# A change to a kernel

A Trainium2 kernel in raw Bass. Each change is traced through the code before it is run; then its result is given, and at the end why.

## The inputs

From the reference program:

~~~python
D_MODEL = 1024
BATCH = 1
SEQ = 256
DEPTH = 1
HEAD_DIM = 64
MOBA_HEADS = 8
SB_HEADS = 8
MOBA_WIDTH = MOBA_HEADS * HEAD_DIM
SB_WIDTH = SB_HEADS * HEAD_DIM
MOBA_BLOCK = 256
MOBA_TOPK = 3
MOBA_Q_CHUNK = 16
SB_Q_BLOCK = 128
MEM_TOKENS = 256
X_HEADS = 4
X_HEAD_DIM = 128
X_WIDTH = X_HEADS * X_HEAD_DIM
D_FF = 4 * D_MODEL
IN_COLS = 3 * MOBA_WIDTH + 3 * SB_WIDTH + 2 * D_MODEL
RMS_EPS = 1e-6
NEG = -1e30
kernel_name = "hybrid_moba_stickbreak_gated_block"
_drawn_inputs = setup_inputs
def setup_inputs(seed: int = 0) -> dict:
    key = jax.random.key(seed)
    ks = jax.random.split(key, 20)
    def w(k, shape, fan_in):
        return jax.random.normal(k, shape, jnp.float32) * (fan_in ** -0.5)
    def gain(k, shape):
        return 1.0 + 0.02 * jax.random.normal(k, shape, jnp.float32)
    L = DEPTH
    return {
        "x": jax.random.normal(ks[0], (BATCH, SEQ, D_MODEL), jnp.float32),
        "mem": jax.random.normal(ks[1], (BATCH, MEM_TOKENS, D_MODEL), jnp.float32),
        "g_mix": gain(ks[2], (L, D_MODEL)),
        "w_in": w(ks[3], (L, D_MODEL, IN_COLS), D_MODEL),
        "w_br_moba": w(ks[4], (L, MOBA_WIDTH, D_MODEL), MOBA_WIDTH),
        "w_br_sb": w(ks[5], (L, SB_WIDTH, D_MODEL), SB_WIDTH),
        "w_out": w(ks[6], (L, D_MODEL, D_MODEL), D_MODEL),
        "g_cross": gain(ks[7], (L, D_MODEL)),
        "g_mem": gain(ks[8], (L, D_MODEL)),
        "w_xq": w(ks[9], (L, D_MODEL, X_WIDTH), D_MODEL),
        "w_xkv": w(ks[10], (L, D_MODEL, 2 * X_WIDTH), D_MODEL),
        "w_xo": w(ks[11], (L, X_WIDTH, D_MODEL), X_WIDTH),
        "g_mlp": gain(ks[12], (L, D_MODEL)),
        "w_up": w(ks[13], (L, D_MODEL, D_FF), D_MODEL),
        "w_down": w(ks[14], (L, D_FF, D_MODEL), D_FF),
        "g_final": gain(ks[15], (D_MODEL,)),
    }
def setup_inputs(seed=0):
    import zlib
    import numpy as np
    out = dict(_drawn_inputs(seed))
    spreads = {}
    factors = {'g_mix': 5.273, 'g_cross': 8.0, 'g_mem': 8.0, 'g_mlp': 9.989, 'g_final': 8.056}
    for name, (base, spread) in spreads.items():
        noise = np.random.default_rng([zlib.crc32(name.encode()), seed]).standard_normal(out[name].shape)
        drawn = base * np.exp(spread * noise) if base else spread * noise
        out[name] = __import__('jax').numpy.asarray(drawn.astype(out[name].dtype))
    for name, factor in factors.items():
        out[name] = (out[name] * factor).astype(out[name].dtype)
    return out
~~~

## The kernel

This version passes the check below. Parts that the changes do not touch are left out, as marked.

~~~python
import concourse.bass as bass
from concourse import mybir
from contextlib import ExitStack
P = 128
def weight_chunks(width, xw, d, ff):
    qkv, at = 3 * width, {}
    cols = [("w_in", 0, 8, base + 256 * j, 256) for base in (0, qkv) for j in range(4)]
    cols += [("w_in", 4 * j, 4, base, 512) for base in (2 * width, qkv + 2 * width) for j in range(2)]
    at["gate"] = len(cols)
    cols += [("w_in", 0, 8, 2 * qkv + 256 * j, 256) for j in range(2 * d // 256)]
    mem_k = [("w_xkv", 0, 8, 256 * j, 256) for j in range(2)]
    mem_v = [("w_xkv", 4 * j, 4, xw, 512) for j in range(2)]
# ... lines 13 to 31 left out
def hybrid_layer(nc, x, head0, head, chunk1, chunk2, mem, memT, g_final, weights, ff, out):
# ... lines 33 to 38 left out
    HEADS, DH = 8, 64
    WIDTH = HEADS * DH
# ... lines 41 to 48 left out
    GATE0, BR0, OUT0, XQ0, XO0, UP0 = (at_chunk[n] for n in ("gate", "branch", "out", "xq", "xo", "up"))
# ... lines 50 to 72 left out
    with ctx:
        at = [(nc.sbuf_base + 31) // 32 * 32]
        def place(name, shape, dt=fp32, over=None):
# ... lines 76 to 78 left out
            offset = at[0] if over is None else over
            t = nc.alloc_sbuf_tensor_at(name, shape, dt, offset=offset)
            if over is None:
                at[0] += (size + 31) // 32 * 32
            return t, offset
        def sb(name, shape, dt=fp32, over=None):
            return place(name, shape, dt, over)[0]
        def skip_to(place_in_512):
            at[0] += (place_in_512 - at[0]) % 512
        def by_tokens(name, step, place_in_512):
            skip_to(place_in_512)
            return place(name, [P, KT, SEQ + step // 4], f32r)
        def sem(name):
            return ctx.enter_context(nc.semaphore(name))
        raw, o = place("raw", [P, RAW, CH])
        w_lo = sb("w_lo", [P, RAW, CH], f32r, over=o)
        w_hi = sb("w_hi", [P, RING, CH], f32r)
        res = sb("res", [P, TOK, D])
        hT_hi_all, _ = by_tokens("hT_hi", 0, 192)
        hT_hi = hT_hi_all[:, :, 0:SEQ]
        hT_lo_all, _ = by_tokens("hT_lo", 0, 320)
        hT_lo = hT_lo_all[:, :, 0:SEQ]
        skip_to(128)
        o = at[0]
        mT_hi_all, _ = by_tokens("mT_hi", 0, 192)
        mT_hi = mT_hi_all[:, :, 0:SEQ]
        mT_lo_all, _ = by_tokens("mT_lo", 0, 320)
        mT_lo = mT_lo_all[:, :, 0:SEQ]
        skip_to(128)
        t_hi = sb("t_hi", [P, 2, 4 * 512], f32r, over=o)
        qkT, o = place("qkT", [P, 16, SEQ])
        zeros = sb("zeros", [P, P], over=o)
        mixT_hi = sb("mixT_hi", [P, KT, SEQ], f32r, over=o)
        mixT_lo = sb("mixT_lo", [P, KT, SEQ], f32r, over=o + 8192)
        xqT = sb("xqT", [P, XH, SEQ], over=o)
        t_sum = sb("t_sum", [P, 2, 4 * 512], over=o)
        t_lo = sb("t_lo", [P, 2, 4 * 512], f32r, over=o)
        v_tok, o = place("v_tok", [P, TOK, 2 * WIDTH])
        mkT = sb("mkT", [P, XH, SEQ], over=o)
        mv_tok = sb("mv_tok", [P, TOK, XW], over=o + 4096)
        gfin = sb("gfin", [P, D], over=o)
        gateT, o = place("gateT", [P, 16, SEQ])
# ... lines 121 to 126 stand in the diff
        aT_lo_all, _ = by_tokens("aT_lo", 0, 320)
        aT_lo = aT_lo_all[:, :, 0:SEQ]
        skip_to(128)
        f_hi = sb("f_hi", [P, 2, 8 * P], f32r, over=o)
        f_lo = sb("f_lo", [P, 2, 8 * P], f32r, over=o + 8192)
        alibi, o = place("alibi", [P, HEADS, SEQ])
        mo_u = sb("mo_u", [P, 2, 384])
        mo_pT = sb("mo_pT", [P, 2, 384])
        sb_aT = sb("sb_aT", [P, 2, 384])
        sb_t, o_t = place("sb_t", [P, 2, 384])
        sp_hi = sb("sp_hi", [P, 2, 384], f32r, over=o_t)
        sb_sp, o_sp = place("sb_sp", [P, 2, 384])
        sp_lo = sb("sp_lo", [P, 2, 384], f32r, over=o_sp)
        gated_a = sb("gated_a", [P, 2, 512], over=o)
        gated_b = sb("gated_b", [P, 2, 512], over=o + 4096)
        x_p = sb("x_p", [P, XH, 512], over=o)
        x_pT = sb("x_pT", [P, XH, 512], over=o + 8192)
        relu = sb("relu", [P, 512], over=o)
        p1_copy = sb("p1_copy", [P, 512], over=o + 2048)
        forms = sb("forms", [P, 8 * P], over=o + 4096)
        scratch = sb("scratch", [P, 4, 512], over=o + 8192)
        v_form = sb("v_form", [P, 512], over=o + 16384)
        w_form = sb("w_form", [P, 512], over=o + 18432)
        gains_room, o = place("gains_room", [P, GAINS])
        HEAD = KT * 2 * SEQ
        head_all = sb("head_all", [P, HEAD + GAINS], over=o - 4 * HEAD)
        gT = head_all[:, HEAD:HEAD + GAINS]
        def head_tile(k):
            return head_all[:, 2 * SEQ * (KT - 1 - k):2 * SEQ * (KT - k)]
        ident = sb("ident", [P, P])
        neg_ones_r = sb("neg_ones_r", [P, P], f32r)
        neg_ones = neg_ones_r[:, :].bitcast(fp32)
        ident_r = sb("ident_r", [P, P], f32r)
        neg_tri_r = sb("neg_tri_r", [P, P], f32r)
        future_r = sb("future_r", [P, 2, P], f32r)
        rstd_diag = sb("rstd_diag", [P, SEQ])
        rstd_row = sb("rstd_row", [P, SEQ])
        mem_row = sb("mem_row", [P, SEQ])
        half = sb("half", [P, 2])
        neg_rstd = sb("neg_rstd", [P, 2])
        stat = sb("stat", [P, 5, 2])
        var = sb("var", [P, 5, 2])
        rstd = sb("rstd", [P, 5, 2])
        mo_max = sb("mo_max", [P, 4])
        mo_nmax = sb("mo_nmax", [P, 4])
        mo_sum = sb("mo_sum", [P, 4])
        mo_rsum = sb("mo_rsum", [P, 4])
        x3_ms = sb("x3_ms", [P, TOK, 2])
        x3_part = sb("x3_part", [P, TOK])
        x_scale = sb("x_scale", [P, 2])
        x_max = sb("x_max", [P, XH, 2])
        x_bias = sb("x_bias", [P, XH, 2])
        x_sum = sb("x_sum", [P, XH, 2])
        x_rsum = sb("x_rsum", [P, XH, 2])
        assert at[0] <= nc.sbuf_usable_end
        X, MEM, X1, X2, X3 = range(5)
# ... lines 183 to 189 stand in the diff
        P3, P4, P5, P2, P1, P6, P7 = 1, 2, 3, 5, 4, 6, 7
        X3_BANKS = (P4, P5, P2, P3)
        def UP_BANK(u):
            return 1 if u == 1 else 0
        x_in = [sem(f"x_in{t}") for t in range(TOK)]
        raw_in = [sem(f"raw_in{s}") for s in range(RAW)]
        head_arrived = [sem(f"head_arrived{k}") for k in range(KT - 1)] + [raw_in[0]]
        piece_in = [sem(f"piece_in{i}") for i in range(len(PIECES))]
        piece_hi, piece_lo = sem("piece_hi"), sem("piece_lo")
        diag_ready, row_done, row_ready = sem("diag_ready"), sem("row_done"), sem("row_ready")
        memT_in, mem_in, gfin_in = sem("memT_in"), sem("mem_in"), sem("gfin_in")
        stored = sem("stored")
        ident_ready, masks_ready, alibi_ready = sem("ident_ready"), sem("masks_ready"), sem("alibi_ready")
        zeros_ready = sem("zeros_ready")
        pool_step, dve_step = sem("pool_step"), sem("dve_step")
        w_hi_ready, w_lo_ready, w_used = sem("w_hi_ready"), sem("w_lo_ready"), sem("w_used")
        half_ready, sumsq_act, sumsq_dve = sem("half_ready"), sem("sumsq_act"), sem("sumsq_dve")
        rstd_ready = sem("rstd_ready")
        NAMES = {X: "x", MEM: "mem", X1: "x1", X2: "x2"}
        transposed = {n: sem(f"{NAMES[n]}_transposed") for n in (X1, X2)}
        hi_done = {n: sem(f"{s}_hi_done") for n, s in NAMES.items()}
        lo_done = {n: sem(f"{s}_lo_done") for n, s in NAMES.items()}
        qk_evac, v_evac, gate_evac = sem("qk_evac"), sem("v_evac"), sem("gate_evac")
        mo_s, mo_biased, mo_exp, mo_normed = sem("mo_s"), sem("mo_biased"), sem("mo_exp"), sem("mo_normed")
        mo_t, mo_pt = sem("mo_t"), sem("mo_pt")
        sb_z, sb_abs, sb_e, sb_ln = sem("sb_z"), sem("sb_abs"), sem("sb_e"), sem("sb_ln")
        sb_raw, sp_hi_done, sp_lo_done, sb_c = sem("sb_raw"), sem("sp_hi_done"), sem("sp_lo_done"), sem("sb_c")
        sb_exp, sb_av = sem("sb_exp"), sem("sb_av")
        att_hi, att_lo = sem("att_hi"), sem("att_lo")
        sig_ready = sem("sig_ready")
        mixed, mix_hi, mix_lo = sem("mixed"), sem("mix_hi"), sem("mix_lo")
        x1_ready, x2_ready = sem("x1_ready"), sem("x2_ready")
        mk_evac, mv_evac, xq_evac = sem("mk_evac"), sem("mv_evac"), sem("xq_evac")
        x_s, x_biased, x_exp, x_normed = sem("x_s"), sem("x_biased"), sem("x_exp"), sem("x_normed")
        x_t, x_pt, x_av, xo_hi, xo_lo = sem("x_t"), sem("x_pt"), sem("x_av"), sem("xo_hi"), sem("xo_lo")
# ... lines 225 to 234 left out
        def _(sp):
# ... lines 236 to 253 left out
            for c in range(4, LOOP0):
# ... lines 255 to 257 left out
                if c == 9:
                    sp.wait_ge(sumsq_act, 1)
                    sp.wait_ge(sumsq_dve, 1)
# ... lines 261 to 274 left out
        def _(pool):
# ... lines 276 to 281 left out
            step(nc.gpsimd.memset(ident[:, :], 0.0))
            nc.gpsimd.affine_select(out=ident[:, :], in_=ident[:, :], compare_op=ALU.not_equal, fill=1.0, base=0,
# ... lines 284 to 290 left out
            pool.wait_ge(sumsq_dve, 1)
            rsqrt(X)
            step(nc.gpsimd.memset(neg_ones, -1.0))
            nc.gpsimd.affine_select(out=neg_tri_r[:, :], in_=neg_ones, compare_op=ALU.is_ge, fill=0.0, base=0,
                                    pattern=[[-1, P]], channel_multiplier=1).then_inc(masks_ready, 1)
            step(nc.gpsimd.memset(future_r[:, :, :].bitcast(fp32), 0.0))
            step(nc.gpsimd.affine_select(out=future_r[:, :, :], in_=future_r[:, :, :].bitcast(fp32),
                                         compare_op=ALU.is_gt, fill=NEG, base=0, pattern=[[0, 2], [1, P]],
                                         channel_multiplier=-1))
            nc.gpsimd.tensor_copy(ident_r[:, :], ident[:, :]).then_inc(masks_ready, 1)
            step(nc.gpsimd.iota(alibi[:, 0, :], pattern=[[1, SEQ]], base=-P, channel_multiplier=-1,
                                allow_small_or_imprecise_dtypes=True))
            for h in range(HEADS - 1, -1, -1):
                step(nc.gpsimd.tensor_scalar(alibi[:, h, :], alibi[:, 0, :], 2.0 ** (-8.0 * (h + 1) / HEADS), 0.0,
                                             ALU.mult, ALU.add))
            for h in range(HEADS):
                last = nc.gpsimd.affine_select(out=alibi[:, h, :], in_=alibi[:, h, :], compare_op=ALU.is_ge, fill=NEG,
                                               base=P, pattern=[[-1, SEQ]], channel_multiplier=1)
                last.then_inc(alibi_ready, 1)
            pool.wait_ge(sumsq_dve, 2)
            rsqrt(MEM)
            pool.wait_ge(sumsq_dve, 3)
            rsqrt(X1)
            for t in range(TOK):
                pool.wait_ge(sumsq_act, 2 * t + 2)
                nc.gpsimd.tensor_scalar(x3_part[:, t:t + 1], x3_ms[:, t, 0:1], EPS, 0.0, ALU.add, ALU.add)\
                    .then_inc(x3_parted, 1)
                pool.wait_ge(x3_mean, t + 1)
                nc.gpsimd.tensor_tensor(rstd[:, X3, t:t + 1], var[:, X3, t:t + 1], half[:, 0:1], ALU.pow)\
                    .then_inc(rstd_ready, 1)
        T_AT = {X1: [(b, m) for b in (0, 1, 6, 7) for m in range(2)],
                X2: [(0, 0), (1, 0), (7, 0), (4, 0), (2, 0), (2, 1), (3, 0), (3, 1)]}
        def t_tile(n, k):
            b, m = T_AT[n][k]
            return bank[b][:, SEQ * m:SEQ * m + SEQ]
        def bank_full(n, k):
# ... lines 327 to 332 stand in the diff
            nc.scalar.preload_act_table_set("natural_log_exp_and_others")
            def split_hi(slot, rslot, arrived, used):
                act.wait_ge(raw_in[rslot], arrived)
                if used is not None:
                    act.wait_ge(w_used, used)
                copy(w_hi[:, slot, :], raw[:, rslot, :], ACT.Copy).then_inc(w_hi_ready, 1)
            def split(c):
                split_hi(c % RING, c % RAW, 16 * (c // RAW + 1), c - RING + 1 if c >= RING else None)
            def high_T(n, k, dst, g):
                act.wait_ge(transposed[n], bank_full(n, k))
                copy(dst[:, k, :], t_tile(n, k), ACT.Copy, scale=gT[:, g + k:g + k + 1]).then_inc(hi_done[n], 1)
            def high_in(n, k, dst, whole, g):
                copy(dst[:, k, :], whole[:, k, :], ACT.Copy, scale=gT[:, g + k:g + k + 1])\
                    .then_inc(hi_done[n], 1)
            def split_piece(i):
                c, k0, k1 = PIECES[i]
                cols = slice(k0 * 256, k1 * 256)
                act.wait_ge(raw_in[c] if k1 == KT else piece_in[i], 16)
                copy(w_hi[:, c, cols], raw[:, c, cols], ACT.Copy)\
                    .then_inc(w_hi_ready if k1 == KT else piece_hi, 1)
            for k in range(KT):
                act.wait_ge(head_arrived[k], 16)
                copy(hT_hi[:, k, :], head_tile(k)[:, 0:SEQ], ACT.Copy, scale=gT[:, G_MIX + k:G_MIX + k + 1])\
                    .then_inc(hi_done[X], 1)
                copy(w_hi[:, 0, k * SEQ:k * SEQ + SEQ], head_tile(k)[:, SEQ:2 * SEQ], ACT.Copy)\
                    .then_inc(w_hi_ready if k == KT - 1 else piece_hi, 1)
            for i in range(KT, len(PIECES)):
                split_piece(i)
            split(3)
            act.wait_ge(x_in[0], 16)
            copy(xs[:, 0, :], res[:, 0, :], ACT.Square, accum_out=stat[:, X, 0:1]).then_inc(sumsq_act, 1)
            for c in range(4, 12):
                split(c)
            act.wait_ge(rstd_ready, 1)
            def v_out(b):
                act.wait_ge(w_used, 10 + 2 * b)
                for t in range(TOK):
                    copy(v_tok[:, t, b * WIDTH:(b + 1) * WIDTH], bank[V_BANKS[b][t]][:, :], ACT.Copy,
                         scale=rstd[:, X, t:t + 1]).then_inc(v_evac, 1)
            def att_high(p):
                act.wait_ge(sb_av, p + 1)
                copy(aT_hi[:, p:p + 5:4, :], bank[ATT_O].rearrange("p (b q) -> p b q", b=2), ACT.Copy)\
                    .then_inc(att_hi, 1)
            def softplus_exp(p):
                act.wait_ge(sb_z, p + 1)
                if p:
                    act.wait_ge(sb_c, p)
                copy(sb_t[:, :, :], banks[:, SB_Z[0]:SB_Z[1] + 1, 0:384], ACT.Abs).then_inc(sb_abs, 1)
                act.wait_ge(sb_abs, p + 1)
                copy(sb_t[:, :, :], sb_t[:, :, :], ACT.Exp, scale=-1.0).then_inc(sb_e, 1)
                act.wait_ge(sb_e, p + 1)
                copy(sb_t[:, :, :], sb_t[:, :, :], ACT.Ln, bias=1.0).then_inc(sb_ln, 1)
                act.wait_ge(mo_biased, p + 1)
                for i in range(2):
                    for q, (a, b) in enumerate(((0, 128), (128, 384))):
                        last = copy(mo_u[:, i, a:b], mo_u[:, i, a:b], ACT.Exp,
                                    bias=mo_nmax[:, 2 * i + q:2 * i + q + 1],
                                    accum_out=mo_sum[:, 2 * i + q:2 * i + q + 1])
                last.then_inc(mo_exp, 1)
                act.wait_ge(sb_raw, p + 1)
                copy(sp_hi[:, :, :], sb_sp[:, :, :], ACT.Copy).then_inc(sp_hi_done, 1)
            act.wait_ge(memT_in, 16)
            split(12)
            softplus_exp(0)
            v_out(0)
            split(13)
            for k in range(KT):
                high_in(MEM, k, mT_hi, memT_raw, G_MEM)
                if k == KT // 2:
                    split(14)
            v_out(1)
# ... lines 404 to 417 stand in the diff
                    s = gateT[:, 8 * b + 4 * n:8 * b + 4 * n + 4, :]
                    copy(s, s, ACT.Sigmoid).then_inc(sig_ready, 1)
                if n == 0:
                    split(24)
            for j in range(4):
                act.wait_ge(mixed, j + 1)
                copy(flat(mixT_hi[:, 2 * j:2 * j + 2, :]), gated_a[:, j % 2, :], ACT.Copy).then_inc(mix_hi, 1)
                if j == 1:
                    split(25)
                    split(26)
                if j == 2:
                    split(27)
            for c in range(28, 31):
                split(c)
            nc.scalar.preload_act_table_set("natural_log_exp_and_others")
            split(31)
            for k in range(KT):
                high_T(X1, k, hT_hi, G_CROSS)
            split(32)
            split(33)
            for j in range(2):
                act.wait_ge(w_used, XQ0 + j + 1)
                copy(flat(xqT[:, 2 * j:2 * j + 2, :]), bank[(7, 4)[j]][:, :], ACT.Copy).then_inc(xq_evac, 1)
                if j == 0:
                    split(34)
            for h in range(XH):
                act.wait_ge(x_biased, h + 1)
                for t in range(TOK):
                    last = copy(x_p[:, h, SEQ * t:SEQ * t + SEQ], bank[X_S[h]][:, SEQ * t:SEQ * t + SEQ], ACT.Exp,
                                bias=x_bias[:, h, t:t + 1], scale=x_scale[:, t:t + 1],
                                accum_out=x_sum[:, h, t:t + 1])
                last.then_inc(x_exp, 1)
            act.wait_ge(w_used, MV[1] + 1)
            act.wait_ge(rstd_ready, 2)
            for t in range(TOK):
                copy(mv_tok[:, t, :], bank[MV_BANKS[t]][:, :], ACT.Copy, scale=rstd[:, MEM, t:t + 1])\
                    .then_inc(mv_evac, 1)
            split(35)
            for p in range(2):
                act.wait_ge(x_av, 2 * p + 2)
                copy(aT_hi[:, 2 * p:2 * p + 2, :], bank[p].rearrange("p (b q) -> p b q", b=2), ACT.Copy)\
# ... lines 459 to 461 left out
            def high_up(u, i=0):
# ... lines 463 to 465 left out
                copy(w_hi[:, c % RING, :], raw[:, c % RAW, :], ACT.Copy).then_inc(up_hi, 1)
            def high_down(u, i=0, cols=3 * H):
# ... lines 468 to 470 left out
                copy(w_hi[:, c % RING, 0:cols], raw[:, c % RAW, 0:cols], ACT.Copy).then_inc(down_hi, 1)
            def high_t13(u, i=0):
# ... lines 473 to 475 left out
                copy(t_hi[:, u % 2, 0:2 * H], t_sum[:, u % 2, 0:2 * H], ACT.Copy).then_inc(t13_hi, 1)
            def high_t24(u, i=0):
                act.wait_ge(t_made, 3 * PER * i + (3 * u + 3))
                copy(t_hi[:, u % 2, 2 * H:4 * H], t_sum[:, u % 2, 2 * H:4 * H], ACT.Copy).then_inc(t24_hi, 1)
            def square_relu(u, i=0):
                act.wait_ge(w_used, BODY * i + (up_chunk(u) + 1))
                copy(relu[:, :], bank[UP_BANK(u)][:, :], ACT.Relu).then_inc(u_relu, 1)
# ... lines 483 to 485 left out
                copy(forms[:, 0:4 * P], relu[:, :], ACT.Square).then_inc(u_sq, 1)
            def high_forms(u, i=0, made=3, upto=8):
                act.wait_ge(s_made, 3 * PER * i + (3 * u + made))
                first = P if upto == 8 else 0
                copy(f_hi[:, u % 2, first:upto * P], forms[:, first:upto * P], ACT.Copy).then_inc(f_hi_done, 1)
# ... lines 491 to 510 left out
            for t in range(TOK):
                copy(xs[:, t, :], res[:, t, :], ACT.Square, accum_out=stat[:, X2, t:t + 1]).then_inc(x2_sumsq, 1)
# ... lines 513 to 526 left out
            copy(p1_copy[:, :], bank[P1][:, :], ACT.Copy).then_inc(p1_out, 1)
            for t in range(TOK):
                for c in range(2):
                    act.wait_ge(x3_ready, 2 * t + c + 1)
                    copy(scratch[:, 2 * t + c, :], res[:, t, 512 * c:512 * c + 512], ACT.Square, scale=D ** -0.5,
# ... lines 532 to 534 left out
                copy(var[:, X3, t:t + 1], x3_ms[:, t, 1:2], ACT.Identity, bias=x3_part[:, t:t + 1]).then_inc(x3_mean, 1)
            act.wait_ge(gained, 4)
            act.wait_ge(rstd_ready, 5)
            copy(xs[:, 1, D // 2:D], xs[:, 1, D // 2:D], ACT.Copy, scale=rstd[:, X3, 1:2]).then_inc(fin_act, 1)
        @block.vector
        def _(dve):
# ... lines 541 to 548 left out
            def split_lo(slot, rslot, hi):
                dve.wait_ge(w_hi_ready, hi)
                low(w_lo[:, rslot, :], raw[:, rslot, :], w_hi[:, slot, :]).then_inc(w_lo_ready, 1)
            def split(c):
                split_lo(c % RING, c % RAW, c + 1)
# ... lines 554 to 564 left out
            def split_piece(i):
# ... lines 566 to 568 left out
                low(w_lo[:, c, cols], raw[:, c, cols], w_hi[:, c, cols])\
                    .then_inc(w_lo_ready if k1 == KT else piece_lo, 1)
            def diagonal(n, rows):
                dve.wait_ge(rstd_ready, rows)
                for t in range(TOK):
                    last = nc.vector.tensor_scalar(rstd_diag[:, t * P:(t + 1) * P], ident[:, :], rstd[:, n, t:t + 1],
                                                   -1.0, ALU.mult, ALU.mult)
                last.then_inc(diag_ready, 1)
            def spread(dst, b, rows):
                dve.wait_ge(row_done, rows)
                nc.vector.tensor_copy(dst[:, :], bank[b][:, 0:SEQ]).then_inc(row_ready, 1)
# ... lines 580 to 584 left out
            for k in range(KT):
# ... lines 586 to 591 left out
                low(w_lo[:, 0, k * SEQ:k * SEQ + SEQ], head_tile(k)[:, SEQ:2 * SEQ], w_hi[:, 0, k * SEQ:k * SEQ + SEQ])\
                    .then_inc(w_lo_ready if k == KT - 1 else piece_lo, 1)
            for i in range(KT, len(PIECES)):
                split_piece(i)
            split(3)
            dve.wait_ge(x_in[1], 16)
            sum_squares(xs[:, 1, :], res[:, 1, :], X, 1).then_inc(sumsq_dve, 1)
            dve.wait_ge(ident_ready, 1)
            diagonal(X, 1)
            split(4)
            spread(rstd_row, X_ROW_BANK, 1)
            dve.wait_ge(row_ready, 1)
            for c in range(8):
# ... lines 605 to 608 left out
                split(c + 5)
# ... lines 610 to 612 left out
            last.then_inc(sumsq_dve, 1)
            def att_low(p):
                dve.wait_ge(att_hi, p + 1)
                low(aT_lo[:, p:p + 5:4, :], bank[ATT_O].rearrange("p (b q) -> p b q", b=2), aT_hi[:, p:p + 5:4, :])\
                    .then_inc(att_lo, 1)
            def scores(p):
                dve.wait_ge(mo_s, p + 1)
                if p:
                    dve.wait_ge(mo_t, p)
                for i in range(2):
                    for q, (a, b, c) in enumerate(((0, 128, 128), (128, 384, 0))):
                        last = nc.vector.tensor_tensor_reduce(out=mo_u[:, i, a:b], in0=bank[MO_S[i]][:, a:b],
                                                              in1=alibi[:, 2 * p + i, c:SEQ], scale=1.0, scalar=-3e38,
                                                              op0=ALU.add, op1=ALU.max,
                                                              accum_out=mo_max[:, 2 * i + q:2 * i + q + 1])
                step(last)
                nc.vector.tensor_scalar(mo_nmax[:, :], mo_max[:, :], -1.0, None, ALU.mult).then_inc(mo_biased, 1)
                dve.wait_ge(sb_ln, p + 1)
                nc.vector.scalar_tensor_tensor(sb_sp[:, :, :], banks[:, SB_Z[0]:SB_Z[1] + 1, 0:384], 0.0, sb_t[:, :, :],
                                               ALU.max, ALU.add).then_inc(sb_raw, 1)
                dve.wait_ge(mo_exp, p + 1)
                step(nc.vector.reciprocal(mo_rsum[:, :], mo_sum[:, :]))
                for i in range(2):
                    for q, (a, b) in enumerate(((0, 128), (128, 384))):
                        last = nc.vector.tensor_scalar(mo_u[:, i, a:b], mo_u[:, i, a:b],
                                                       mo_rsum[:, 2 * i + q:2 * i + q + 1], None, ALU.mult)
                last.then_inc(mo_normed, 1)
                dve.wait_ge(sp_hi_done, p + 1)
                low(sp_lo[:, :, :], sb_sp[:, :, :], sp_hi[:, :, :]).then_inc(sp_lo_done, 1)
            dve.wait_ge(alibi_ready, HEADS)
            scores(0)
            diagonal(MEM, 2)
            split(13)
            for k in range(KT):
                low_in(MEM, k, mT_hi, mT_lo, memT_raw, G_MEM)
                if k == KT // 2:
                    split(14)
            split(15)
            spread(mem_row, MEM_ROW_BANK, 2)
            def gate_out(h):
                dve.wait_ge(w_used, GATE0 + h + 1)
                nc.vector.tensor_tensor(gateT[:, 2 * h:2 * h + 2, :], halves_of(bank[h % 2][:, :]),
# ... lines 655 to 673 stand in the diff
                dve.wait_ge(w_used, MK[i] + 1)
                nc.vector.tensor_tensor(mkT[:, 2 * i:2 * i + 2, :], halves_of(bank[b][:, :]), twice(mem_row[:, :]),
                                        ALU.mult).then_inc(mk_evac, 1)
            mem_k_out(0, 3)
            for j in range(4):
                n, jj = j // 2, j % 2
                dve.wait_ge(w_used, BR0 + 2 * n + 1)
                dve.wait_ge(sig_ready, 2 * n + 1)
                if j >= 2:
                    dve.wait_ge(mix_hi, j - 1)
                nc.vector.tensor_tensor(gated_a[:, jj, :], bank[4 * n + jj][:, :], flat(gateT[:, 2 * j:2 * j + 2, :]),
                                        ALU.mult)
                dve.wait_ge(w_used, BR0 + 2 * n + 2)
                dve.wait_ge(sig_ready, 2 * n + 2)
                step(nc.vector.tensor_tensor(gated_b[:, jj, :], bank[4 * n + 2 + jj][:, :],
                                             flat(gateT[:, 8 + 2 * j:10 + 2 * j, :]), ALU.mult))
                nc.vector.tensor_tensor(gated_a[:, jj, :], gated_a[:, jj, :], gated_b[:, jj, :], ALU.add)\
                    .then_inc(mixed, 1)
                dve.wait_ge(mix_hi, j + 1)
                low(flat(mixT_lo[:, 2 * j:2 * j + 2, :]), gated_a[:, jj, :], flat(mixT_hi[:, 2 * j:2 * j + 2, :]))\
                    .then_inc(mix_lo, 1)
                if j == 1:
                    split(25)
                    split(26)
            for c in range(27, 31):
                split(c)
            def wait_tile(t, c, n, used):
                i = 2 * t + c
                dve.wait_ge(*((tile_done, 3 * n + i + 1) if i < 3 else (w_used, used)))
            def add_residual(n, used, banks, done):
                for t in range(TOK):
                    for c in range(2):
                        wait_tile(t, c, n, used)
                        s = res[:, t, 512 * c:512 * c + 512]
                        last = nc.vector.tensor_tensor(s, bank[banks[2 * t + c]][:, :], s, ALU.add)
                    last.then_inc(done, 1)
            add_residual(0, OUT0 + 4, (0, 1, 2, 3), x1_ready)
            split(31)
# ... lines 712 to 714 left out
            split(32)
# ... lines 716 to 718 left out
            last.then_inc(sumsq_dve, 1)
            split(33)
            dve.wait_ge(rstd_ready, 3)
            step(nc.vector.tensor_scalar(x_scale[:, :], rstd[:, X1, :], XDH ** -0.5, None, ALU.mult))
            for h in range(XH):
# ... lines 724 to 728 left out
                if h == 1:
                    split(34)
# ... lines 731 to 745 left out
            split(35)
# ... lines 747 to 890 left out
        def _(pe):
            mm, tr = nc.tensor.matmul, nc.tensor.transpose
            def weights_T(c, xh, xl, k0, nk, outs, used, kt_wait=None, between=None):
                cols = CH // nk
                if used is not None:
                    pe.wait_ge(w_lo_ready, used)
# ... lines 897 to 899 left out
                for k, m in order:
# ... lines 901 to 907 left out
                    for n, (w, v) in enumerate(((wh, xh), (wh, xl), (wl, xh))):
# ... lines 909 to 911 left out
            def weights_move(chunk, xh, xl, k0, nk, outs, used, start, stop, tiles=False, between=None):
                cols = CH // nk
                wh, wl = w_hi[:, chunk % RING, :], w_lo[:, chunk % RAW, :]
                pe.wait_ge(w_lo_ready, used)
                for t in range(TOK):
                    for cs in ([[0], [1]] if tiles else [range(cols // 512)]):
                        for k in range(nk):
# ... lines 919 to 921 left out
                            for n, (s, w) in enumerate(((sh, wh), (sh, wl), (sl, wh))):
                                for c in cs:
                                    last = mm(outs[t][c], s, w[:, k * cols + 512 * c:k * cols + 512 * c + 512],
                                              start=start and k == 0 and n == 0, stop=stop and k == nk - 1 and n == 2)
                        if tiles and (t, cs) != (TOK - 1, [1]):
                            last.then_inc(tile_done, 1)
                last.then_inc(w_used, 1)
            def halves(b):
                return [bank[b][:, 0:SEQ], bank[b][:, SEQ:2 * SEQ]]
            def transpose_stream(n, src, ready):
                for t in range(TOK):
                    pe.wait_ge(ready, t + 1)
                    for k in range(KT):
                        last = tr(t_tile(n, k)[:, t * P:(t + 1) * P], src[:, t, k * P:(k + 1) * P], ident[:, :])
                        if t == TOK - 1:
                            last.then_inc(transposed[n], 1)
            pe.wait_ge(zeros_ready, 1)
            for _ in range(WARM_UP):
                mm(bank[7][:, 0:P], zeros[:, :], zeros[:, :], start=True, stop=True)
            def pieces_of(c):
                def wait(k):
                    if c == 0:
                        pe.wait_ge(lo_done[X], k + 1)
                    for i, (chunk, k0, k1) in enumerate(PIECES):
                        if (chunk, k0) == (c, k):
                            pe.wait_ge(*((w_lo_ready, c + 1) if k1 == KT else (piece_lo, piece_no(i))))
                return wait
            def spread_rstd(b, n):
                pe.wait_ge(masks_ready, 1)
                pe.wait_ge(diag_ready, n)
                mm(bank[b][:, 0:SEQ], neg_ones, rstd_diag[:, :], start=True, stop=True).then_inc(row_done, 1)
            for c in range(8):
                if c == X_ROW_BANK:
                    pe.wait_ge(row_ready, 1)
                weights_T(c, hT_hi, hT_lo, 0, KT, halves(c), c + 1 if c > 2 else None,
                          pieces_of(c) if c <= 2 else None,
# ... lines 958 to 964 stand in the diff
                    q, k = qkT[r, p, :], qkT[r, 4 + p, :]
                    mm(bank[MO_S[i]][:, 0:128], q[:, 0:P], k[:, 0:P], start=True, stop=True)
                for i, r in heads:
                    q, k = qkT[r, p, :], qkT[r, 4 + p, :]
                    last = mm(bank[MO_S[i]][:, 128:384], q[:, P:SEQ], k, start=True, stop=True)
                last.then_inc(mo_s, 1)
                for i, r in heads:
                    q, k = qkT[r, 8 + p, :], qkT[r, 12 + p, :]
                    mm(bank[SB_Z[i]][:, 0:256], k[:, 0:P], q, start=True, stop=False, skip_group_check=True)
                for i, r in heads:
                    q, k = qkT[r, 8 + p, :], qkT[r, 12 + p, :]
                    mm(bank[SB_Z[i]][:, 256:384], k[:, P:SEQ], q[:, P:SEQ], start=False, stop=False,
                       skip_group_check=True)
                if p == 0:
                    pe.wait_ge(masks_ready, 2)
                for i in range(2):
                    last = mm(bank[SB_Z[i]][:, 0:384].rearrange("p (b q) -> p b q", b=3)[:, 0:3:2, :], ident_r[:, :],
                              future_r[:, :, :], start=False, stop=False, skip_group_check=True)
                last.then_inc(sb_z, 1)
            for c in range(8, 12):
                b, j = divmod(c - 8, 2)
                if c == 8:
                    pe.wait_ge(qk_evac, 2)
                weights_move(c, hT_hi, hT_lo, 4 * j, 4, [[bank[V_BANKS[b][t]]] for t in range(TOK)], c + 1,
                             j == 0, j == 1)
                if c == 9:
                    pe.wait_ge(qk_evac, 8)
                    scores(0)
            def gate(h, m):
                c = GATE0 + h
                for kk in range(KT):
                    a = kk * 256 + m * P
                    wh, wl = w_hi[:, c % RING, a:a + P], w_lo[:, c % RAW, a:a + P]
                    for n, (w, v) in enumerate(((wh, hT_hi), (wh, hT_lo), (wl, hT_hi))):
                        last = mm(halves(h % 2)[m], w, v[:, kk, :], start=kk == 0 and n == 0,
                                  stop=kk == KT - 1 and n == 2)
# ... lines 1001 to 1007 stand in the diff
                        for i in range(2):
                            v0 = b * WIDTH + DH * (2 * p + i)
# ... lines 1010 to 1015 stand in the diff
                    spread_rstd(MEM_ROW_BANK, 2)
                else:
                    pe.wait_ge(gate_evac, 2 * p - 1)
                pe.wait_ge(w_lo_ready, GATE0 + 2 * p + 1)
                gate(2 * p, 0)
                gate(2 * p, 1).then_inc(w_used, 1)
                pe.wait_ge(sp_lo_done, p + 1)
                for i in range(2):
                    z = bank[SB_Z[i]]
                    for sp in (sp_hi, sp_lo):
                        mm(z[:, 128:256], neg_ones_r[:, :], sp[:, i, 256:384], start=False, stop=False,
                           skip_group_check=True)
                    mm(z[:, 0:384], neg_tri_r[:, :], sp_hi[:, i, :], start=False, stop=False, skip_group_check=True)
# ... lines 1029 to 1051 stand in the diff
            pe.wait_ge(att_lo, 4)
            for n in range(2):
                for b in range(2):
                    c = BR0 + 2 * n + b
                    o = 4 * n + 2 * b
                    if c == BR0 + 1:
                        pe.wait_ge(mk_evac, 1)
                    if c == BR0 + 2:
                        pe.wait_ge(sb_exp, HEADS // 2)
                    weights_T(c, aT_hi, aT_lo, 4 * b, 4, halves(o) + halves(o + 1), c + 1)
            for j in range(4):
                c = OUT0 + j
                pe.wait_ge(mix_lo, j + 1)
                if j == 0:
                    pe.wait_ge(mixed, 2)
                weights_move(c, mixT_hi, mixT_lo, 2 * j, 2, [[bank[0], bank[1]], [bank[2], bank[3]]], c + 1,
                             j == 0, j == 3, tiles=j == 3)
            pe.wait_ge(mix_lo, 4)
            weights_T(MK[1], mT_hi, mT_lo, 0, KT, halves(4), MK[1] + 1)
            transpose_stream(X1, res, x1_ready)
            mv_out = [[bank[b]] for b in MV_BANKS]
            weights_move(MV[0], mT_hi, mT_lo, 0, 4, mv_out, MV[0] + 1, True, False)
            pe.wait_ge(lo_done[X1], KT)
            pe.wait_ge(mk_evac, 2)
            def cross_scores(p):
                pe.wait_ge(xq_evac, p + 1)
                for h in (2 * p, 2 * p + 1):
                    for t in range(TOK):
                        last = mm(bank[X_S[h]][:, SEQ * t:SEQ * t + SEQ], xqT[:, h, t * P:(t + 1) * P], mkT[:, h, :],
                                  start=True, stop=True)
                    last.then_inc(x_s, 1)
            weights_T(XQ0, hT_hi, hT_lo, 0, KT, halves(7), XQ0 + 1)
            weights_T(XQ0 + 1, hT_hi, hT_lo, 0, KT, halves(4), XQ0 + 2, None, lambda: cross_scores(0))
            weights_move(MV[1], mT_hi, mT_lo, 4, 4, mv_out, MV[1] + 1, False, True,
                         between=lambda: cross_scores(1))
            for h in range(XH):
                pe.wait_ge(x_normed, h + 1)
                b_ = bank[X_PT[h]]
                for kt in range(2):
                    for t in range(TOK):
                        last = tr(b_[:, SEQ * kt + P * t:SEQ * kt + P * t + P],
                                  x_p[:, h, SEQ * t + P * kt:SEQ * t + P * kt + P], ident[:, :])
# ... lines 1094 to 1111 left out
            def down(u, i=0, start=False):
# ... lines 1113 to 1118 left out
                for p, a, (wh, wl), n in ((P1, A11, singles, B11), (P6, S2, sums, T2), (P7, S3, sums, T3),
# ... lines 1120 to 1124 left out
                    for j, (s, w) in enumerate(((sh, wh), (sh, wl), (sl, wh))):
# ... lines 1126 to 1130 left out
            def down_plain(u):
# ... lines 1132 to 1135 left out
                for p, pairs in ((P4, ((A21, B11), (A22, B21))), (P5, ((A21, B12), (A22, B22))),
                                 (P2, ((A11, B11), (A12, B21))), (P3, ((D1, B12), (D2, B22)))):
                    for k, (a, n) in enumerate(pairs):
                        sh, sl = f_hi[:, b, a * P:a * P + P], f_lo[:, b, a * P:a * P + P]
                        for j, (s, w) in enumerate(((sh, wh), (sh, wl), (sl, wh))):
# ... lines 1141 to 1154 left out
def kernel(**inputs):
# ... lines 1156 to 1164 left out
    for i, (w, *_) in enumerate(chunks):
# ... lines 1166 to 1183 left out
~~~

## The check

Each version is built for the chip and then run in the instruction-level simulator with its race detector on. The run must end, and the outputs must be finite and agree with the reference within bounds. A version can fail by a data race, a semaphore race, a deadlock, NaN or inf, wrong values, a read of memory that it has not written, or a refusal by the build. The simulator fills memory that was never written with NaN and refuses most reads of bytes that still belong to an earlier tile.

## Change 1, to the kernel above

~~~diff
--- before.py
+++ after.py
@@ -121,6 +121,7 @@
         xs = sb("xs", [P, TOK, D], over=o)
         memT_raw = sb("memT_raw", [P, KT, SEQ], over=o)
         mem_tok = sb("mem_tok", [P, TOK, D], over=o + 8192)
+        sb_aT1 = sb("sb_aT1", [P, 2, 384], over=o + 12288)
         o = at[0]
         aT_hi_all, _ = by_tokens("aT_hi", 0, 192)
         aT_hi = aT_hi_all[:, :, 0:SEQ]
@@ -183,7 +184,7 @@
         G_MIX, G_CROSS, G_MEM, G_MLP = range(0, 32, 8)
         banks = ctx.enter_context(nc.psum_tensor("bank", [P, 8, 512], fp32))
         bank = [banks[:, i, :] for i in range(8)]
-        MO_S, MO_PT, SB_Z, ATT_O = (2, 3), (6, 3), (4, 5), 7
+        MO_S, MO_PT, SB_Z, ATT_O = (2, 3), 6, (4, 5), 7
         WARM_UP = 8
         V_BANKS, MV_BANKS, X_S, X_PT = ((0, 1), (6, 7)), (5, 2), (0, 1, 3, 6), (7, 4, 3, 6)
         X_ROW_BANK, MEM_ROW_BANK = 7, 1
@@ -327,6 +328,13 @@
             return 1 + max(j for j in range(KT) if T_AT[n][j][0] == T_AT[n][k][0])
         def flat(t):
             return t.rearrange("p b t -> p (b t)")
+        def mo_pt_block(i, j):
+            return bank[MO_PT][:, P * j:P * j + P] if i == 0 else banks[:, MO_PT - 2 + j, 384:512]
+        def mo_pt_head(i):
+            return bank[MO_PT][:, 0:384].rearrange("p (j n) -> p j n", j=3) if i == 0 \
+                else banks[:, MO_PT - 2:MO_PT + 1, 384:512]
+        def sb_weights(p):
+            return sb_aT1 if p == 1 else sb_aT
         @block.scalar
         def _(act):
             copy = nc.scalar.activation
@@ -404,14 +412,18 @@
             split(15)
             for p in range(HEADS // 2):
                 act.wait_ge(sb_c, p + 1)
+                if p == 1:
+                    act.wait_ge(sumsq_dve, 2)
+                if p >= 2:
+                    act.wait_ge(sb_av, 2 * p - 3)
+                copy(sb_weights(p)[:, :, :], banks[:, SB_Z[0]:SB_Z[1] + 1, 0:384], ACT.Exp).then_inc(sb_exp, 1)
+                split(GATE0 + 2 * p + 4)
                 if p:
-                    act.wait_ge(sb_av, p)
-                copy(sb_aT[:, :, :], banks[:, SB_Z[0]:SB_Z[1] + 1, 0:384], ACT.Exp).then_inc(sb_exp, 1)
-                split(GATE0 + 2 * p + 4)
+                    att_high(p - 1)
                 if p + 1 < HEADS // 2:
                     softplus_exp(p + 1)
-                att_high(p)
                 split(GATE0 + 2 * p + 5)
+            att_high(HEADS // 2 - 1)
             act.wait_ge(gate_evac, 8)
             for n in range(2):
                 for b in range(2):
@@ -655,19 +667,23 @@
                                         twice(rstd_row[:, :]), ALU.mult).then_inc(gate_evac, 1)
             dve.wait_ge(lo_done[MEM], KT)
             for p in range(HEADS // 2):
+                if p == HEADS // 2 - 1:
+                    dve.wait_ge(sb_av, 2)
                 gate_out(2 * p)
+                split(GATE0 + 2 * p + 4)
+                if p:
+                    att_low(p - 1)
                 dve.wait_ge(mo_t, p + 1)
                 if p:
                     dve.wait_ge(sb_av, p)
                 for i in range(2):
-                    last = nc.vector.tensor_copy(mo_pT[:, i, :], bank[MO_PT[i]][:, 0:384])
+                    last = nc.vector.tensor_copy(mo_pT[:, i, :].rearrange("p (j n) -> p j n", j=3), mo_pt_head(i))
                 last.then_inc(mo_pt, 1)
-                split(GATE0 + 2 * p + 4)
                 if p + 1 < HEADS // 2:
                     scores(p + 1)
                 gate_out(2 * p + 1)
-                att_low(p)
                 split(GATE0 + 2 * p + 5)
+            att_low(HEADS // 2 - 1)
             split(24)
             def mem_k_out(i, b):
                 dve.wait_ge(row_ready, 2)
@@ -958,7 +974,7 @@
                           (lambda: spread_rstd(X_ROW_BANK, 1)) if c == 3 else None)
             def scores(p):
                 if p:
-                    pe.wait_ge(mo_pt, p)
+                    pe.wait_ge(mo_normed, p)
                     pe.wait_ge(sb_exp, p)
                 heads = [(i, slice(DH * i, DH * i + DH)) for i in range(2)]
                 for i, r in heads:
@@ -1001,7 +1017,7 @@
                 return last
             def attended(p):
                 o = bank[ATT_O]
-                for b, a_ in enumerate((mo_pT, sb_aT)):
+                for b, a_ in enumerate((mo_pT, sb_weights(p))):
                     if b == 1:
                         pe.wait_ge(sb_exp, p + 1)
                     for kt, (qa, qb, ka, kb) in enumerate(((0, 256, 0, 256), (128, 256, 256, 384))):
@@ -1010,6 +1026,11 @@
                             last = mm(o[DH * i:DH * i + DH, SEQ * b + qa:SEQ * b + qb], v_tok[:, kt, v0:v0 + DH],
                                       a_[:, i, ka:kb], start=b == 0 and kt == 0, stop=kt == 1, skip_group_check=True)
                 last.then_inc(sb_av, 1)
+            def attend(p):
+                pe.wait_ge(mo_pt, p + 1)
+                if p:
+                    pe.wait_ge(att_lo, p)
+                attended(p)
             for p in range(HEADS // 2):
                 if p == 0:
                     pe.wait_ge(v_evac, 2)
@@ -1029,23 +1050,22 @@
                     last = mm(z[:, 0:384], neg_tri_r[:, :], sp_lo[:, i, :], start=False, stop=True,
                               skip_group_check=True)
                 last.then_inc(sb_c, 1)
+                pe.wait_ge(*((gate_evac, 2 * p) if p else (row_ready, 2)))
+                pe.wait_ge(w_lo_ready, GATE0 + 2 * p + 2)
+                gate(2 * p + 1, 0)
+                if p:
+                    attend(p - 1)
                 pe.wait_ge(mo_normed, p + 1)
                 if p == 0:
                     pe.wait_ge(v_evac, 4)
                 for i in range(2):
                     for j in range(3):
-                        t = tr(bank[MO_PT[i]][:, P * j:P * j + P], mo_u[:, i, P * j:P * j + P], ident[:, :])
+                        t = tr(mo_pt_block(i, j), mo_u[:, i, P * j:P * j + P], ident[:, :])
                 t.then_inc(mo_t, 1)
-                pe.wait_ge(*((gate_evac, 2 * p) if p else (row_ready, 2)))
-                pe.wait_ge(w_lo_ready, GATE0 + 2 * p + 2)
-                gate(2 * p + 1, 0)
                 if p + 1 < HEADS // 2:
                     scores(p + 1)
                 gate(2 * p + 1, 1).then_inc(w_used, 1)
-                pe.wait_ge(mo_pt, p + 1)
-                if p:
-                    pe.wait_ge(att_lo, p)
-                attended(p)
+            attend(HEADS // 2 - 1)
             pe.wait_ge(lo_done[MEM], KT)
             weights_T(MK[0], mT_hi, mT_lo, 0, KT, halves(3), MK[0] + 1)
             pe.wait_ge(gate_evac, 8)
~~~

### Trace

1. Hunks in order.
- Allocation: `sb_aT1` [P,2,384], 3072 bytes, at `o + 12288`, beside `mem_tok` at `o + 8192`.
- Banks: `MO_PT` goes from (6,3) to 6.
- Helpers: `mo_pt_block`, `mo_pt_head`, `sb_weights`. Head 0 uses bank 6 columns 0:384. Head 1 uses columns 384:512 of banks 4, 5, 6.
- ACT loop: exp into `sb_weights(p)`, waits on `sumsq_dve` 2 and on `sb_av` 2p-3, and `att_high(p - 1)` moved.
- DVE loop: `sb_av` 2 before `gate_out(6)`, split and `att_low(p - 1)` earlier, and strided copies into `mo_pT`.
- PE `scores`: the wait on `mo_pt` p becomes `mo_normed` p.
- PE `attended`: reads `sb_weights(p)`.
- PE loop: `attend(p - 1)` and `gate(2p+1, 0)` now stand before the transposes, and the last `attend(3)` follows the loop.

2. Does `sb_aT1` clash in SBUF? `gateT` is 16*256*4 = 16384 bytes, 1024 per block, so bytes 12288 to 15360 are blocks 12, 13 and 14, and part of `mem_tok[:,1,:]`. Block 12 is first written by `gate_out(6)` (blocks 2h:2h+2), and DVE now waits for `sb_av` 2 first, which is `attended(1)` completing, the only reader. `gate_out(7)` follows on the same queue. The exp at p=1 waits `sumsq_dve` 2, raised by the memory square sum. The lines that read `mem_tok` are left out; the printed increment likely covers them.

3. Is `sb_aT` reused too early? p=0 writes `sb_aT`. p=2 waits `sb_av` 1, so `attended(0)` is done. p=3 waits `sb_av` 3, so `attended(2)` is done. p=1 writes the other buffer. Each reuse has its reader finished.

4. `mo_pT` and bank 7: the DVE copy at p waits `sb_av` p, so `attended(p-1)` has read `mo_pT`. `attend(p)` waits `att_lo` p before bank 7 is rewritten. `mo_u` is rewritten by DVE `scores(p+1)` after `mo_t` p+1. All three hold.

5. Deadlock, first trip. PE p=0: gate 0, `w_used` 13, `sb_c` 1, `row_ready` 2 (DVE spread before the loop), gate(1,0), `mo_normed` 1, `mo_t` 1, scores(1) on `sb_exp` 1, gate(1,1), `w_used` 14. ACT p=0: `sb_c` 1, `sb_exp` 1, split(16), softplus_exp(1), split(17). DVE p=0: gate_out(0), split(16), `mo_t` 1, `mo_pt` 1, scores(1), gate_out(1), split(17). The trip closes.

6. Middle trip p=1. PE reaches attend(0) after `gate_evac` 2, with `mo_pt` 1 and `sb_exp` 1 present, giving `sb_av` 1. ACT att_high(0) gives `att_hi` 1, and DVE att_low(0) gives `att_lo` 1. PE has meanwhile needed only `mo_normed` 2, which DVE gave in trip 0. Then `mo_t` 2, `mo_pt` 2 and scores(2) on `sb_exp` 2 follow.
Last trip p=3: PE attend(2) needs `mo_pt` 3, `att_lo` 2 and `sb_exp` 3, all from trip 2. It gives `sb_av` 3, which ACT's exp(3) and DVE's copy need. attend(3) needs `mo_pt` 4, `att_lo` 3 and `sb_exp` 4, and none of these waits for anything after it. RAW and RING are not printed, but the splits keep their order among chunks 16 to 23, and their `w_used` counts likely come from gates of earlier chunks. No cycle appears.

7. Accumulation bits in banks 4 and 5. Is an open group hurt by head 1's transposes? The SB_Z group ends with `stop=True` before `sb_c`, earlier on PE, and scores(p+1) opens the next group after the transposes. TensorE completes matmuls in order, so no partial sum is lost.

8. Who else touches banks 4 and 5 while the transposes write them? After `sb_c` p+1, ACT runs `copy(sb_weights(p)..., banks[:, SB_Z[0]:SB_Z[1] + 1, 0:384], ACT.Exp)`. It reads banks 4 and 5 on all partitions and then raises `sb_exp` p+1. PE's waits between `sb_c` and `tr(mo_pt_block(1, 0), ...)` at p=0 are `row_ready` 2, `w_lo_ready` 14, `mo_normed` 1 and `v_evac` 4. None follows exp(0). `mo_normed` 1 comes from DVE scores(0), which precedes the exp. At p=1 the additional waits are `mo_pt` 1, `att_lo` none for attend(0), and `sb_exp` 1, one short of the 2 that exp(1) raises. So a PE write to bank 4 or 5 and an ACT read of the same bank and quadrants are unordered. The bytes differ (384:512 against 0:384), but the Trainium skill's PSUM page says disjoint columns of one bank still collide and that banks must be semaphore-guarded. Before the change, head 1 went to bank 3, which ACT does not read there.

9. The DVE side. `tensor_copy(mo_pT[:, 1, :]..., banks[:, 4:7, 384:512])` runs after `mo_t` p+1 and raises `mo_pt` p+1. PE goes from the transposes directly to `scores(p + 1)`, whose waits are now `mo_normed` p+1 and `sb_exp` p+1. Both can be met before that copy starts. `mm(bank[SB_Z[i]][:, 0:256], ..., start=True)` then writes banks 4 and 5, and clears the written bits of the whole bank, while DVE reads columns 384:512. The removed `pe.wait_ge(mo_pt, p)` is the line that had ordered exactly this. For p=0, PE next meets `mo_pt` 1 only in attend(0), after scores(1). A second unordered pair stands.
That copy can also meet ACT's exp(p) or Abs(p+1) reading banks 4 and 5; no wait links them.

10. Does the passing code tolerate such pairs elsewhere? `bank_full` makes readers of transposed tiles wait for the last tile of the same bank, and `gate(1, 0)` waits `row_ready` 2 for bank 1. Those waits keep engines apart by bank, which fits a check that counts bank conflicts.

11. Later users. BR0+2 writes banks 4 and 5 after `sb_exp` 4, and attend(3) has waited `mo_pt` 4. MK[0] uses bank 3 with its last DVE read long finished. The copy's shapes are [P,3,128] on both sides and PSUM is its only input, so the operands are legal.

12. Weighing: SBUF reuse, semaphore counts and progress all close. The unclosed places are banks 4 and 5: transposes against the ACT exp at p=0, then the DVE copy against scores(1). Neither pair is ordered by any wait. Values would likely be right, since bytes are disjoint, so the forecast is a reported bank conflict; the remaining doubt is whether the detector compares banks or only bytes.

Verdict before the run: it fails with a data race (chance of passing: 24 in 100).

### Result

The version failed with a data race.

~~~text
PsumBankConflict: PSUM bank conflict (core 0): PE WRITE(bank) and the earlier Activation READ(bank) both use PSUM bank 4, partitions 0-31, and nothing orders them: the earlier instruction is Activation instruction #57 and engine PE is only synchronized with Activation instructions through #56.
Prior Instruction I-538 : ACT Activation wait:S[sb_c]>=1 out=[dt.float32@sb_aT_81_set:[[768, 128], [1, 768]]] in=[dt.float32@bank_set+2048:[[4096, 128], [512, 2], [1, 384]], 0, 1, 0] func=ActivationFunctionType.Exp  update:S[sb_exp]++1
Current Instruction I-2471 :  PE Matmult out=[dt.float32@bank_set+2432:[[4096, 128], [1, 128]]] in=[dt.float32@ident_98_set:[[128, 128], [1, 128]], dt.float32@mo_u_79_set+384:[[768, 128], [1, 128]]] start_tensor_calc=True stop_tensor_calc=True is_transpose=True tile_size=(128, 128) tile_position=(0, 0) 
~~~

## Trying a fix

Step 8 found the reported pair: I-2471, head 1's transpose into bank 4, against I-538, the `Exp` that raises `sb_exp` 1. Step 9's pair needs mending too. Required: `sb_exp` p+1 before the transposes, and `mo_pt` p before only the bank 4 and 5 score matmuls.

~~~diff
--- before.py
+++ after.py
@@ -985,4 +985,6 @@
                     last = mm(bank[MO_S[i]][:, 128:384], q[:, P:SEQ], k, start=True, stop=True)
                 last.then_inc(mo_s, 1)
+                if p:
+                    pe.wait_ge(mo_pt, p)
                 for i, r in heads:
                     q, k = qkT[r, 8 + p, :], qkT[r, 12 + p, :]
@@ -1059,4 +1061,5 @@
                 if p == 0:
                     pe.wait_ge(v_evac, 4)
+                pe.wait_ge(sb_exp, p + 1)
                 for i in range(2):
                     for j in range(3):
~~~

The `Exp` now precedes the transposes, and through `mo_t` the DVE copy; the copy precedes the next SB_Z group and thus the next `Abs`. The MO_S matmuls in banks 2 and 3 stay ahead of `mo_pt`. The new risk is a deadlock: the copy follows `split(GATE0 + 2 * p + 4)`, whose buffers likely need only `w_used` counts already raised if RAW and RING are at least 4. At p=3, `sb_av` 3 precedes the new `sb_exp` wait. Chance of passing: 86 in 100.

The patched version passed the check.

The run passed, so both waits together close the banks 4 and 5 conflicts and no deadlock appeared; it was not run on a chip. The `mo_pt` wait was not tested alone. The patch cures the fault. It gives up part of the overlap: bank 4 and 5 score matmuls again wait for DVE's copy, and the transposes wait for the `Exp`. Only head 1's first two blocks, in banks 4 and 5, need that second wait; the other blocks go to bank 6, so the try's "before the transposes" is somewhat wider than the rule requires. The forecast's RAW and RING sizes were a guess at left-out lines.

## Why change 1 failed

The deciding rule is in the message and in the Trainium skill's PSUM page: two engines on one bank and quadrant must be ordered, even at disjoint columns.

Before the change, head 1's transposes and DVE's copy stayed out of banks 4 and 5, and `scores` waited for that copy before any of its matmuls.

A chip would be harmed if the accesses overlap: the page gives `PSUM_COLLISION`, status 1004 and wrong data for colliding reads (not run).

The trace in hindsight. The forecast of the trace was right, and step 8 decided it. One clause of step 9 is false: it says no wait links the DVE copy to ACT's exp(p). In the failing version DVE runs `split(GATE0 + 2 * p + 4)` before the copy. That split waits for the `w_hi_ready` count which ACT raises in its own `split(GATE0 + 2 * p + 4)`, after exp(p), so exp(p) is ordered before the copy.

Step 9's other pairs, the copy against `scores(p + 1)` and against Abs(p+1), are not named by the message. They follow from the printed waits, and the patched version orders both through `mo_pt`.

The doubt in step 12 is settled: the checker compares banks and partitions, as the columns 384:512 and 0:384 do not meet. Its remark that values would likely be right does not hold for a chip if the accesses overlap. Step 2 rested in part on left-out readers of `mem_tok`, and steps 5 and 6 on unprinted RAW and RING. The patched version keeps `sb_aT1`, the bank layout and the new loop order, so with the two waits added none of them fails the check.

To carry over. When a change packs scratch into the unused columns of a PSUM bank, list every engine that touches that bank at any column on the same 32-partition quadrants. For each pair of accesses by different engines, find the wait or chain of waits that orders it, and check that the same change does not remove it.
